# A change to a kernel

A Trainium2 kernel in Tile. Each change is traced through the code before it is run; then its result is given, and at the end why.

## The inputs

From the reference program:

~~~python
D_MODEL = 1024
BATCH = 1
SEQ = 512
DEPTH = 2
MEM_LEN = 256
MLA_HEADS = 6
MLA_NOPE = 64
MLA_ROPE = 32
MLA_V = 64
MLA_Q_RANK = 256
MLA_KV_RANK = 128
ROPE_THETA = 10000.0
DIFF_HEADS = 6
DIFF_HD = 32
MOBA_HEADS = 4
MOBA_HD = 64
MOBA_BLOCK = 256
MOBA_TOPK = 3
MOBA_Q_CHUNK = 32
Q_BLOCK = 128
CROSS_HEADS = 4
CROSS_HD = D_MODEL // CROSS_HEADS
D_FF = 4 * D_MODEL
EPS = 1e-6
NEG = -1e30
N_ALIBI = DIFF_HEADS + MOBA_HEADS
C_Q = MLA_Q_RANK
C_KV = MLA_KV_RANK
C_KR = MLA_ROPE
C_DIFF = DIFF_HEADS * 2 * DIFF_HD
C_MOBA = MOBA_HEADS * MOBA_HD
D_IN = C_Q + C_KV + C_KR + 3 * C_DIFF + 3 * C_MOBA
D_MIX = MLA_HEADS * MLA_V + DIFF_HEADS * 2 * DIFF_HD + MOBA_HEADS * MOBA_HD
kernel_name = "hymba_style_mla_diff_moba_trunk"
_drawn_inputs = setup_inputs
def setup_inputs(seed: int = 0) -> dict:
    key = jax.random.key(seed)
    k = jax.random.split(key, 24)
    L = DEPTH
    f32 = jnp.float32
    nrm = lambda kk, shape, scale: jax.random.normal(kk, shape, f32) * scale
    gain = lambda kk, shape: 1.0 + 0.02 * jax.random.normal(kk, shape, f32)
    offset = jax.random.randint(k[2], (BATCH, 1), 0, 1024, dtype=jnp.int32)
    positions = offset + jnp.arange(SEQ, dtype=jnp.int32)[None, :]
    return {
        "x": nrm(k[0], (BATCH, SEQ, D_MODEL), 1.0),
        "mem": nrm(k[1], (BATCH, MEM_LEN, D_MODEL), 1.0),
        "positions": positions,
        "attn_norm": gain(k[3], (L, D_MODEL)),
        "w_in": nrm(k[4], (L, D_MODEL, D_IN), D_MODEL ** -0.5),
        "mla_q_norm": gain(k[5], (L, MLA_Q_RANK)),
        "mla_w_uq": nrm(k[6], (L, MLA_Q_RANK, MLA_HEADS * (MLA_NOPE + MLA_ROPE)), MLA_Q_RANK ** -0.5),
        "mla_kv_norm": gain(k[7], (L, MLA_KV_RANK)),
        "mla_w_ukv": nrm(k[8], (L, MLA_KV_RANK, MLA_HEADS * (MLA_NOPE + MLA_V)), MLA_KV_RANK ** -0.5),
        "diff_lambda_q1": nrm(k[9], (L, DIFF_HD), 0.1),
        "diff_lambda_k1": nrm(k[10], (L, DIFF_HD), 0.1),
        "diff_lambda_q2": nrm(k[11], (L, DIFF_HD), 0.1),
        "diff_lambda_k2": nrm(k[12], (L, DIFF_HD), 0.1),
        "diff_sub_norm": gain(k[13], (L, 2 * DIFF_HD)),
        "w_out": nrm(k[14], (L, D_MIX, D_MODEL), D_MIX ** -0.5),
        "cross_norm": gain(k[15], (L, D_MODEL)),
        "mem_norm": gain(k[16], (L, D_MODEL)),
        "cross_wq": nrm(k[17], (L, D_MODEL, D_MODEL), D_MODEL ** -0.5),
        "cross_wkv": nrm(k[18], (L, D_MODEL, 2 * D_MODEL), D_MODEL ** -0.5),
        "cross_wo": nrm(k[19], (L, D_MODEL, D_MODEL), D_MODEL ** -0.5),
        "mlp_norm": gain(k[20], (L, D_MODEL)),
        "mlp_w1": nrm(k[21], (L, D_MODEL, D_FF), D_MODEL ** -0.5),
        "mlp_w2": nrm(k[22], (L, D_FF, D_MODEL), D_FF ** -0.5),
        "final_norm": gain(k[23], (D_MODEL,)),
    }
def setup_inputs(seed=0):
    import zlib
    import numpy as np
    out = dict(_drawn_inputs(seed))
    spreads = {}
    factors = {'attn_norm': 3.059,
     'mla_q_norm': 8.0,
     'mla_kv_norm': 8.0,
     'diff_lambda_q1': 4.641,
     'diff_lambda_k1': 8.0,
     'diff_sub_norm': 5.104,
     'cross_norm': 8.0,
     'mem_norm': 8.0,
     'final_norm': 2.873}
    for name, (base, spread) in spreads.items():
        noise = np.random.default_rng([zlib.crc32(name.encode()), seed]).standard_normal(out[name].shape)
        drawn = base * np.exp(spread * noise) if base else spread * noise
        out[name] = __import__('jax').numpy.asarray(drawn.astype(out[name].dtype))
    for name, factor in factors.items():
        out[name] = (out[name] * factor).astype(out[name].dtype)
    return out
~~~

## The kernel

This version passes the check below. Parts that the changes do not touch are left out, as marked.

~~~python
import math
import numpy as np
import concourse.bass as bass
import concourse.tile as tile
from concourse import mybir
from concourse.masks import make_identity
F32 = mybir.dt.float32
F32R = mybir.dt.float32r
I32 = mybir.dt.int32
AF = mybir.ActivationFunctionType
ALU = mybir.AluOpType
P = 128
D = 1024
KT = 8
S = 512
NQ = 4
MEM = 256
L = 2
MLA_H = 6
DIFF_H = 6
MOBA_H = 4
EPS = 1e-6
MASK = -1e30
FAR = -2.56e32
TOP = 3.0e38
N_ALIBI = DIFF_H + MOBA_H
SLOPES = [float(np.float32(2.0 ** (-8.0 * (h + 1) / N_ALIBI))) for h in range(N_ALIBI)]
KEY_COL = [0, 512, 896, 1152, 1280]
# ... lines 29 to 34 left out
MAGIC = 12582912.0
class Filler:
    def __init__(self):
        self.todo = []
        self.over = {None}
    def add(self, name, steps, after=None):
        self.todo.append((name, steps, after))
    def step(self):
        try:
            return next(self.todo[0][1])
        except StopIteration:
            self.todo.pop(0)
            return 0
    def run(self, time):
        busy = False
        while self.todo and self.todo[0][2] in self.over and time > 0:
            time -= self.step()
            busy = True
        return busy
    def drain(self, name=None):
        while any(n == name for n, _, _ in self.todo) if name else self.todo:
            assert self.todo[0][2] in self.over
            self.step()
class Norm:
    def __init__(self):
        self.waiting = []
    def then(self, call):
        if self.waiting is None:
            call()
        else:
            self.waiting.append(call)
class Trunk:
    def __init__(self, nc, tc, pools, a, out):
        self.nc, self.tc, self.a, self.out = nc, tc, a, out
        self.const, self.sb, self.ps = pools
        self.n = 0
        self.label = "x"
        self.wcount = 0
        self.last_pe = None
        self.hooks = []
        self.fast_sums = False
    def name(self, s):
        self.n += 1
        return f"{s}_{self.label}_{self.n}"
    def pair(self, tag):
        return self.sb.tile([P, 2, S], F32R, tag=tag, name=self.name(tag), bufs=self.bufs[tag])
    def tmp(self):
        return self.sb.tile([P, S], F32, tag="tmp", name=self.name("tmp"), bufs=self.bufs["tmp"])
    def small(self, w):
        tag = "small" if w <= 8 else "tmp"
        w0 = 8 if w <= 8 else S
        return self.sb.tile([P, w0], F32, tag=tag, name=self.name("small"), bufs=self.bufs[tag])[:, :w]
    def psum(self, tag):
        return self.ps.tile([P, S], F32, tag=tag, name=self.name(tag), bufs=self.pbufs[tag])
    def split(self, hi, lo, x, gain=None):
        nc = self.nc
        if gain is None:
            nc.scalar.copy(hi, x)
            nc.vector.tensor_tensor(lo, x, hi.bitcast(F32), ALU.subtract)
        else:
            nc.scalar.activation(hi, x, AF.Copy, scale=gain)
            nc.vector.scalar_tensor_tensor(lo, x, gain, hi.bitcast(F32), ALU.mult, ALU.subtract)
    def weights(self, src):
        nc = self.nc
        n = src.shape[1]
        with self.tc.high_priority(offset=self.whp):
            raw = self.sb.tile([P, S], F32, tag="raw", name=self.name("raw"), bufs=self.bufs["raw"])[:, :n]
            nc.sync.dma_start(raw, src)
            w = self.pair("w")[:, :, :n]
            nc.scalar.copy(w[:, 0, :], raw)
            self.wcount += 1
            eng = nc.gpsimd if self.pool_lo(self.wcount) else nc.vector
            eng.tensor_tensor(w[:, 1, :], raw, w[:, 0, :].bitcast(F32), ALU.subtract)
        return w
    def pool_lo(self, n):
        return n % 2 == 0
    def in_order(self, ins, hold=True):
        if self.last_pe is not None and (hold and self.level >= 1 or self.level == 2):
            self.tc.add_manual_dep(ins.ins, self.last_pe,
                                   mybir.DependencyInfo(mybir.DependencyClass.NoSync, mybir.DependencyReason.DATA),
                                   reason="program order")
        self.last_pe = ins.ins.name
    def mm(self, out, lhs, rhs, start, stop, hold=True):
        self.in_order(self.nc.tensor.matmul(out, lhs, rhs, start=start, stop=stop), hold)
    def transpose(self, out, x):
        self.in_order(self.nc.tensor.transpose(out, x, self.ident))
    def mm3(self, out, lhs, rhs, first, last):
        mm = self.mm
        mm(out, lhs[0], rhs[0], start=first, stop=False, hold=False)
        mm(out, lhs[0], rhs[1], start=False, stop=False, hold=False)
        mm(out, lhs[1], rhs[0], start=False, stop=last, hold=False)
    def proj_steps(self, src, x, n=S, order=range(KT)):
        o = self.psum("mm")
        ws = {}
        for j, k in enumerate(order):
            if k // 4 not in ws:
                g = k // 4
                ws[g] = self.weights(src[:, g * S:(g + 1) * S])
            w = ws[k // 4]
            ks = slice(k % 4 * P, (k % 4 + 1) * P)
            self.mm3(o[:, :n], (w[:, 0, ks], w[:, 1, ks]), x(k), j == 0, j == KT - 1)
            self.tick(n / S)
            yield 3 * n / 2.4
        return o
    def proj(self, src, x, n=S, order=range(KT)):
        return self.run_all(self.proj_steps(src, x, n, order))
    def after(self, ticks, call):
        self.hooks.append([ticks, call])
    def tick(self, n=1):
        for h in self.hooks:
            h[0] -= n
        while any(h[0] <= 0 for h in self.hooks):
            h = next(h for h in self.hooks if h[0] <= 0)
            self.hooks.remove(h)
            h[1]()
    def flush(self):
        while self.hooks:
            self.tick(min(h[0] for h in self.hooks))
    @staticmethod
    def run_all(steps):
        while True:
            try:
                next(steps)
            except StopIteration as e:
                return e.value
    def rsqrt(self, out, x, cols):
        nc = self.nc
        y = self.small(cols)
        nc.gpsimd.tensor_tensor(y, x, self.mhalf[:, :cols], ALU.pow)
        z = self.small(cols)
        nc.vector.tensor_tensor(z, y, y, ALU.mult)
        nc.vector.tensor_tensor(z, z, x, ALU.mult)
        nc.vector.tensor_scalar(z, z, -0.5, 1.5, ALU.mult, ALU.add)
        nc.vector.tensor_tensor(out, y, z, ALU.mult)
    def column_sums(self, sq, ones, ntok, w):
        o = self.psum("t")
        for j in range(ntok):
            self.mm(o[:, j * w:(j + 1) * w], sq[:, j * P:(j + 1) * P], ones, True, True)
        return o
    def row_bcast(self, col, ntok, heads=1, tag="t"):
        o = self.psum(tag)
        if heads > 1:
            w = self.tmp()
            g = ntok * heads
            self.nc.vector.tensor_copy(w.rearrange("p (g d) -> p g d", g=g),
                                       col[:, :g].unsqueeze(2).to_broadcast([P, g, P // heads]))
        for j in range(ntok):
            if heads == 1:
                src = col[:, j:j + 1].to_broadcast([P, P])
            else:
                src = w[:, j * P:(j + 1) * P]
            self.transpose(o[:, j * P:(j + 1) * P], src)
        return o
    def rms_cols(self, sq, ntok, width, bufs):
        ms = self.column_sums(sq, self.ones2, ntok, 2)
        v = self.small(NQ)
        self.nc.vector.tensor_scalar(v[:, :ntok], ms[:, :2 * ntok:2], 1.0 / width, EPS, ALU.mult, ALU.add)
        r = self.sb.tile([P, NQ], F32, tag=f"rcol{bufs}", name=self.name("rcol"), bufs=bufs)
        self.rsqrt(r[:, :ntok], v[:, :ntok], ntok)
        return r
    def norm(self, sq, ntok, bufs):
        n = Norm()
        def columns():
            n.col = self.rms_cols(sq, ntok, D, bufs)
            self.after(self.chain, rows)
        def rows():
            b = self.row_bcast(n.col, ntok)
            w = ntok * P
            n.rows = self.sb.tile([P, w], F32, tag=f"rows{bufs}", name=self.name("rows"), bufs=bufs)
            self.nc.scalar.copy(n.rows, b[:, :w])
            for call in n.waiting:
                call()
            n.waiting = None
        self.after(3, columns)
        return n
    def sum_squares_start(self):
        self.sq = None
    def sum_squares_add(self, x, last):
        nc = self.nc
        s = self.tmp()
        n = x.shape[1]
        nc.scalar.activation(s[:, :n], x, AF.Square)
        if self.sq is not None:
            eng = nc.vector if last or self.fast_sums else nc.gpsimd
            eng.tensor_tensor(s[:, :n], s[:, :n], self.sq[:, :n], ALU.add)
        self.sq = s
    def norm_input(self, k, gain, tag="A"):
        p = self.pair(tag)
        x = self.h[k]
        self.split(p[:, 0, :], p[:, 1, :], x, gain[:, k:k + 1])
        self.sum_squares_add(x, k == KT - 1)
        return p
    def setup(self):
        nc, a, const = self.nc, self.a, self.const
        self.h = []
        for k in range(KT):
            t = const.tile([P, S], F32, name=f"h{k}")
            nc.scalar.dma_start(t, a["xT"][k])
            self.h.append(t)
        self.ident = const.tile([P, P], F32, name="ident")
        make_identity(nc, self.ident)
        self.ones2 = const.tile([P, 2], F32, name="ones2")
        nc.vector.memset(self.ones2, 1.0)
        self.halves = const.tile([P, 2], F32, name="halves")
        nc.vector.memset(self.halves, 0.0)
        nc.vector.memset(self.halves[0:64, 0:1], 1.0)
        nc.vector.memset(self.halves[64:128, 1:2], 1.0)
        self.mhalf = const.tile([P, 8], F32, name="mhalf")
        nc.vector.memset(self.mhalf, -0.5)
        self.gains = {}
        for name, w in (("g_attn", L * KT), ("g_q", L * 2), ("g_kv", L), ("g_sub", L), ("g_cross", L * KT),
                        ("g_mem", L * KT), ("g_mlp", L * KT), ("g_final", KT)):
            t = const.tile([P, w], F32, name=name)
            nc.gpsimd.dma_start(t, a[name])
            self.gains[name] = t
        for l in range(L):
            li = 0.8 - 0.6 * math.exp(-0.3 * l)
            g = self.gains["g_sub"][:, l:l + 1]
            nc.vector.tensor_scalar_mul(g, g, 1.0 - li)
        self.qscale = const.tile([P, 5], F32, name="qscale")
        for t in range(5):
            for e in range(2):
                h = 2 * t + e
                d = 32 if t < 3 else 64
                nc.vector.memset(self.qscale[64 * e:64 * e + 64, t:t + 1], d ** -0.5 / SLOPES[h])
    def setup_lambda(self):
# ... lines 261 to 270 left out
        self.neg_lam = const.tile([P, L], F32, name="neg_lam")
# ... lines 272 to 276 left out
    def setup_rotary(self):
        nc, const = self.nc, self.const
        pc = self.pos_col = const.tile([P, NQ], I32, name="pos_col")
        nc.gpsimd.dma_start(pc, self.a["pos_col"])
        inv = const.tile([P, 16], F32, name="inv")
        for j in range(16):
            nc.gpsimd.memset(inv[:, j:j + 1], INV[j])
        pf = const.tile([P, NQ], F32, name="pos_f")
# ... lines 285 to 291 left out
        high, low = self.small(64), self.small(64)
        nc.vector.tensor_scalar(high, turns, 1.0 / 2048.0, MAGIC, ALU.mult, ALU.add)
        nc.vector.tensor_scalar(high, high, MAGIC, 2048.0, ALU.subtract, ALU.mult)
        nc.vector.tensor_tensor(low, turns, high, ALU.subtract)
        r = ang
        for c in (PI2_1, PI2_2, PI2_3):
            for part in (high, low):
                r2 = self.small(64)
                nc.vector.scalar_tensor_tensor(r2, part, -c, r, ALU.mult, ALU.add)
                r = r2
        again = self.small(64)
        nc.vector.tensor_scalar(again, r, 1.0 / (2 * math.pi), MAGIC, ALU.mult, ALU.add)
        nc.vector.tensor_scalar_sub(again, again, MAGIC)
        for c in (PI2_1, PI2_2, PI2_3):
            r2 = self.small(64)
            nc.vector.scalar_tensor_tensor(r2, again, -c, r, ALU.mult, ALU.add)
            r = r2
        rc = self.small(64)
        nc.vector.tensor_scalar(rc, r, math.pi, -math.pi, ALU.min, ALU.max)
        sin, cos, ab = self.small(64), self.small(64), self.small(64)
        nc.scalar.activation(sin, rc, AF.Sin)
        nc.vector.scalar_tensor_tensor(ab, rc, -1.0, rc, ALU.mult, ALU.min)
        nc.vector.tensor_scalar_add(ab, ab, math.pi / 2)
        nc.scalar.activation(cos, ab, AF.Sin)
        nsin = self.small(64)
        nc.vector.tensor_scalar_mul(nsin, sin, -1.0)
        def v(t):
            return t.rearrange("p (i f) -> p i f", f=16)
        def table(name, groups, scale):
            t = self.tmp().rearrange("p (i c) -> p i c", c=P)
            for j, src in enumerate(groups):
                dst = t[:, :, 16 * j:16 * j + 16]
                if src is None:
                    nc.vector.memset(dst, scale)
                else:
                    nc.vector.tensor_scalar_mul(dst, v(src), scale)
            def turn():
                o = self.psum("t")
                for i in range(NQ):
                    self.transpose(o[:, i * P:(i + 1) * P], t[:, i, :])
                nc.scalar.copy(res, o)
            res = const.tile([P, S], F32, name=name)
            self.after(12, turn)
            return res
        rope = [cos, cos, nsin, sin]
        one = [None] * 4
        sc = 96.0 ** -0.5
        self.tab_q = table("tab_q", one + rope, sc)
        self.tab_k = table("tab_k", [nsin, sin, nsin, sin, cos, cos, cos, cos], 1.0)
    def setup_distances(self):
        nc, a, const = self.nc, self.a, self.const
        pc = self.pos_col
        tri = const.tile([P, S], F32, name="causal")
        nc.gpsimd.memset(tri, 0.0)
        nc.gpsimd.affine_select(tri[:, S - P:], tri[:, S - P:], [[-1, P]], ALU.is_ge, MASK, base=0,
                                channel_multiplier=1)
        self.causal = tri
        pr = self.sb.tile([P, S], I32, tag="tmp", name="pos_row", bufs=self.bufs["tmp"])
        nc.gpsimd.dma_start(pr, a["pos_row"].to_broadcast([P, S]))
        parts = []
        for src, w, kind in ((pr, S, "row"), (pc, NQ, "col")):
            got = []
            for op, arg in ((ALU.arith_shift_right, 12), (ALU.bitwise_and, 4095)):
                if kind == "row":
                    i = self.sb.tile([P, S], I32, tag="tmp", name=self.name("pi"), bufs=self.bufs["tmp"])
                    f = self.tmp()
                else:
                    i = const.tile([P, NQ], I32, name=self.name("pi"))
                    f = const.tile([P, NQ], F32, name=self.name("pf"))
                nc.vector.tensor_single_scalar(i, src, arg, op)
                nc.vector.tensor_copy(f, i)
                got.append(f)
            parts.append(got)
        (rh, rl), (ch, cl) = parts
        self.dneg = []
        for i in range(NQ):
            n = (i + 1) * P
            d = const.tile([P, n], F32, name=f"dneg{i}")
            t = self.tmp()
            nc.vector.tensor_scalar(t[:, :n], rh[:, :n], ch[:, i:i + 1], 4096.0, ALU.subtract, ALU.mult)
            u = self.tmp()
            nc.vector.scalar_tensor_tensor(u[:, :n], rl[:, :n], cl[:, i:i + 1], t[:, :n], ALU.subtract, ALU.add)
            nc.vector.scalar_tensor_tensor(d, u[:, :n], -1.0, u[:, :n], ALU.mult, ALU.min)
            nc.gpsimd.affine_select(d[:, n - P:], d[:, n - P:], [[-1, P]], ALU.is_ge, FAR, base=0,
                                    channel_multiplier=1)
            self.dneg.append(d)
    def evict_values(self, ps):
        nc = self.nc
        v = self.pair("B").rearrange("p a s -> p (a s)").rearrange("p (t j d) -> p t j d", j=4, d=64)
        src = ps.rearrange("p (t e d) -> p t e d", e=2, d=64)
        hi, lo = v[:, :, 0::3, :], v[:, :, 1:3, :]
        nc.scalar.copy(hi, src)
        nc.vector.tensor_tensor(lo, src, hi.bitcast(F32), ALU.subtract)
        return v
    def scores(self, i, q, k, bias, slope):
        nc = self.nc
        n = (i + 1) * P
        s = self.psum("s")
        qs = slice(i * P, (i + 1) * P)
        self.mm3(s[:, :n], (q(0, qs), q(1, qs)), (k(0, slice(0, n)), k(1, slice(0, n))), True, True)
        t = self.tmp()
        st = self.small(2)
        nc.vector.tensor_tensor_reduce(out=t[:, :n], in0=s[:, :n], in1=bias, scale=-slope, scalar=TOP,
                                       op0=ALU.add, op1=ALU.min, accum_out=st[:, 0:1])
        nc.scalar.activation(t[:, :n], t[:, :n], AF.Exp, bias=st[:, 0:1], scale=-1.0, accum_out=st[:, 1:2])
        return t, st[:, 1:2]
# ... lines 398 to 413 left out
    def prob_tile(self):
        return self.sb.tile([P, 2, KEY_COL[NQ]], F32R, tag="pt", name=self.name("pt"), bufs=self.bufs["pt"])
    def mix(self, v, e, pt, o):
        nc = self.nc
        ps = self.psum("o")
        for j in range(NQ):
            lhs = v()[:, j, 2 * e:2 * e + 2, :].rearrange("p a d -> p (a d)")
            for part in range(2):
                self.mm(ps[:, j * P:], lhs, pt[:, part, KEY_COL[j]:KEY_COL[j + 1]], j == 0 and part == 0,
                        j == NQ - 1 and part == 1)
        mine, other = (slice(0, 64), slice(64, 128)) if e == 0 else (slice(64, 128), slice(0, 64))
        t = self.tmp()
        nc.scalar.copy(t[mine, :], ps[other, :])
        nc.vector.tensor_tensor(o[mine, :], ps[mine, :], t[mine, :], ALU.add)
    def finish_pair(self, o):
        p = self.pair("B")
        self.split(p[:, 0, :], p[:, 1, :], o)
        return p
    def head_units(self, maps, bias, slope, v, e, o, mixed, done=None):
        nc = self.nc
        st = {}
        def start(i):
            n = (i + 1) * P
            got = [self.scores(i, q, k, bias(i), slope) for q, k in maps]
            t, sm = got[0]
            if len(maps) == 1:
                r = self.small(1)
                nc.vector.reciprocal(r, sm)
                nc.vector.tensor_scalar_mul(t[:, :n], t[:, :n], r)
            else:
                t2, s2 = got[1]
                nc.vector.scalar_tensor_tensor(t[:, :n], t2[:, :n], mixed(i, sm, s2), t[:, :n], ALU.mult, ALU.add)
            st[i] = t
        def finish(i):
            if i == 0:
                st["pt"] = self.prob_tile()
            self.transpose_probs(i, st[i], st["pt"])
        def tail():
            self.mix(v, e, st["pt"], o())
            if done is not None:
                done()
        return [(lambda i=i: start(i), lambda i=i: finish(i), tail if i == NQ - 1 else None) for i in range(NQ)]
    def pipeline(self, units, fill, fill_time):
        started, tails = [], []
        for u in units + [None] * (self.skew + 1):
            late = tails
            tails = []
            if u is not None:
                u[0]()
                started.append(u)
            if not fill.run(fill_time):
                self.tick(2)
            if len(started) > self.skew or (u is None and started):
                _, finish, tail = started.pop(0)
                finish()
                if tail is not None:
                    tails.append(tail)
            for t in late:
                t()
        for t in tails:
            t()
    def mixer(self, l):
        nc, a = self.nc, self.a
        hn = self.hn
        outs = [None] * KT
        fill = Filler()
        def x(k):
            return hn[k][:, 0, :], hn[k][:, 1, :]
        def latent_steps(srcs, gain, width):
            cs = []
            sq = None
            for j, src in enumerate(srcs):
                ps = yield from self.proj_steps(src, x)
                c = self.tmp()
                nc.scalar.copy(c, ps)
                s = self.tmp()
                nc.scalar.activation(s, c, AF.Square)
                if sq is not None:
                    nc.vector.tensor_tensor(s, s, sq, ALU.add)
                sq = s
                cs.append(c)
            res = [None] * len(cs)
            def columns():
                ms = self.column_sums(sq, self.ones2, NQ, 2)
                v, f = self.small(NQ), self.small(NQ)
                nc.vector.tensor_tensor(v, self.hnorm.col, self.hnorm.col, ALU.mult)
                nc.vector.scalar_tensor_tensor(v, v, 1.0 / width, ms[:, :2 * NQ:2], ALU.mult, ALU.mult)
                nc.vector.tensor_scalar_add(v, v, EPS)
                self.rsqrt(f, v, NQ)
                nc.vector.tensor_tensor(f, f, self.hnorm.col, ALU.mult)
                self.after(self.chain, lambda: rows(f))
            def rows(f):
                b = self.row_bcast(f, NQ)
                for j, c in enumerate(cs):
                    nc.vector.scalar_tensor_tensor(c, c, gain[:, j:j + 1], b, ALU.mult, ALU.mult)
                    res[j] = self.pair("B")
                    self.split(res[j][:, 0, :], res[j][:, 1, :], c)
            self.after(2, lambda: self.hnorm.then(columns))
            return res
        def kv_steps():
            self.ckv = yield from latent_steps([a["w_in"][l, 0]], self.gains["g_kv"][:, l:l + 1], 128)
            ps = yield from self.proj_steps(a["w_in"][l, 1], x)
            t, u = self.tmp(), self.tmp()
            nc.vector.tensor_tensor(t[64:128], ps[64:128], self.tab_k[64:128], ALU.mult)
            nc.vector.tensor_tensor(u[64:128], ps[0:64], self.tab_k[0:64], ALU.mult)
            nc.vector.tensor_tensor(t[64:128], t[64:128], u[64:128], ALU.add)
            self.keys = []
            def keys():
                nc.vector.tensor_tensor(t[64:128], t[64:128], self.hnorm.rows[64:128], ALU.mult)
                for j in range(4):
                    kt = self.pair("B")
                    self.split(kt[64:128, 0, :], kt[64:128, 1, :], t[64:128])
                    self.keys.append(kt)
            self.hnorm.then(keys)
        def cq_steps():
            self.cq = yield from latent_steps([a["w_in"][l, 2], a["w_in"][l, 3]],
                                              self.gains["g_q"][:, 2 * l:2 * l + 2], 256)
        def mla_steps(p, got):
            while None in self.ckv + self.cq or not self.keys:
                self.tick()
            (ckv,), cq = self.ckv, self.cq
            ws = [self.weights(a["w_mla"][l, p, :, :4 * P]), self.weights(a["w_mla"][l, p, :, 4 * P:])]
            def wb(j):
                js = slice(j % 4 * P, (j % 4 + 1) * P)
                return ws[j // 4][:, 0, js], ws[j // 4][:, 1, js]
            ps = self.psum("mm")
            for i in range(NQ):
                isl = slice(i * P, (i + 1) * P)
                self.mm3(ps[:, isl], (ckv[:, 0, isl], ckv[:, 1, isl]), wb(5), True, True)
            got["v"] = self.evict_values(ps)
            self.tick(2)
            yield 1300
            ps = self.psum("mm")
            self.mm3(ps, wb(4), (ckv[:, 0, :], ckv[:, 1, :]), True, True)
            got["k"] = self.keys[2 * (p % 2):2 * (p % 2) + 2]
            for e, k in enumerate(got["k"]):
                self.split(k[0:64, 0, :], k[0:64, 1, :], ps[64 * e:64 * e + 64, :])
# ... lines 551 to 553 left out
            for e in range(2):
                ps = self.psum("mm")
                for j in range(2):
                    self.mm3(ps, wb(2 * e + j), (cq[j][:, 0, :], cq[j][:, 1, :]), j == 0, j == 1)
# ... lines 558 to 564 left out
        def mla_units(p, got):
            units = []
            oo = {}
            def o():
                if "o" not in oo:
                    oo["o"] = self.tmp()
                return oo["o"]
            def done():
                outs[p] = self.finish_pair(o())
            for e in range(2):
                def q(part, c, e=e):
                    return got["q"][e][:, part, c]
                def k(part, c, e=e):
                    return got["k"][e][:, part, c]
                units += self.head_units([(q, k)], lambda i: self.causal[:, S - (i + 1) * P:], 1.0,
                                         lambda: got["v"], e, o, None, done if e else None)
            return units
        def qk_steps(j, got, name, col=None):
            ps = yield from self.proj_steps(a["w_in"][l, j], x)
            def evict():
                t = self.tmp()
                if col is None:
                    nc.vector.tensor_tensor(t, ps, self.hnorm.rows, ALU.mult)
                else:
                    nc.vector.scalar_tensor_tensor(t, ps, self.qscale[:, col:col + 1], self.hnorm.rows, ALU.mult, ALU.mult)
                p = self.pair("B")
                self.split(p[:, 0, :], p[:, 1, :], t)
                got[name] = p
            self.hnorm.then(evict)
        def pair_steps(p, got):
            yield from qk_steps(5 + 3 * p, got, "q", p)
            yield from qk_steps(6 + 3 * p, got, "k")
            ps = yield from self.proj_steps(a["w_in"][l, 4 + 3 * p], x)
            def evict():
                t = self.tmp()
                nc.vector.tensor_tensor(t, ps, self.hnorm.rows, ALU.mult)
                self.after(2, lambda: turn(t))
            def turn(t):
                vt = self.psum("t")
                for i in range(NQ):
                    self.transpose(vt[:, i * P:(i + 1) * P], t[:, i * P:(i + 1) * P])
                got["v"] = self.evict_values(vt)
            self.hnorm.then(evict)
        def pair_units(p, got):
            units = []
            oo = {}
            diff = p < 3
            d = 32 if diff else 64
            def o():
                if "o" not in oo:
                    oo["o"] = self.tmp()
                return oo["o"]
            def part_of(name, g):
                return lambda part, c: got[name][d * g:d * g + d, part, c]
            def r1():
                if "r1" not in oo:
                    oo["r1"] = self.sb.tile([P, 2 * NQ], F32, tag="r1", name=self.name("r1"), bufs=2)
                return oo["r1"]
            def mixed(e):
                def factor(i, s1, s2):
                    r = self.small(2)
                    nc.vector.reciprocal(r[:, 0:1], s2)
                    nc.vector.scalar_tensor_tensor(r[:, 1:2], r[:, 0:1], self.neg_lam[:, l:l + 1], s1, ALU.mult, ALU.mult)
                    nc.vector.reciprocal(r1()[:, 2 * i + e:2 * i + e + 1], s1)
                    return r[:, 1:2]
                return factor
            def done_diff():
                ot, r = o(), r1()
                sq = self.tmp()
                nc.scalar.activation(sq, ot, AF.Square)
                def columns():
                    ms = self.column_sums(sq, self.halves, NQ, 2)
                    vv, f = self.small(8), self.small(8)
                    nc.vector.tensor_tensor(vv, r, r, ALU.mult)
                    nc.vector.scalar_tensor_tensor(vv, vv, 1.0 / 64, ms[:, :8], ALU.mult, ALU.mult)
                    nc.vector.tensor_scalar_add(vv, vv, EPS)
                    self.rsqrt(f, vv, 8)
                    nc.vector.tensor_tensor(f, f, r, ALU.mult)
                    self.after(self.chain, lambda: scale(f))
                def scale(f):
                    fb = self.row_bcast(f, NQ, 2)
                    nc.vector.scalar_tensor_tensor(ot, ot, self.gains["g_sub"][:, l:l + 1], fb, ALU.mult, ALU.mult)
                    outs[3 + p] = self.finish_pair(ot)
                self.after(3, columns)
            def done():
                outs[3 + p] = self.finish_pair(o())
            for e in range(2):
                h = 2 * p + e
                if diff:
                    maps = [(part_of("q", 2 * e + m), part_of("k", 2 * e + m)) for m in range(2)]
                else:
                    maps = [(part_of("q", e), part_of("k", e))]
                last = (done_diff if diff else done) if e else None
                units += self.head_units(maps, lambda i: self.dneg[i], SLOPES[h], lambda: got["v"], e, o,
                                         mixed(e) if diff else None, last)
            return units
        got = {n: {} for n in "d0 d1 d2 m0 m1 m2 o0 o1".split()}
        steps = {"kv": kv_steps, "cq": cq_steps}
        units = {}
        for p in range(3):
            steps[f"d{p}"] = lambda p=p: pair_steps(p, got[f"d{p}"])
            steps[f"m{p}"] = lambda p=p: mla_steps(p, got[f"m{p}"])
            units[f"d{p}"], units[f"m{p}"] = pair_units(p, got[f"d{p}"]), mla_units(p, got[f"m{p}"])
        for p in range(2):
            steps[f"o{p}"] = lambda p=p: pair_steps(3 + p, got[f"o{p}"])
            units[f"o{p}"] = pair_units(3 + p, got[f"o{p}"])
        for n in self.fill_order.split():
            fill.add(n, steps[n](), "m0" if n == "m2" else None)
        fill.add("mem", self.cross_memory_steps(l))
        seq = []
        for n in self.unit_order.split():
            first = True
            for start, finish, tail in units[n]:
                if first:
                    start = lambda n=n, start=start: (fill.drain(n), start())
                    first = False
                seq.append((start, finish, tail))
            start, finish, tail = seq[-1]
            seq[-1] = (lambda n=n, start=start: (start(), fill.over.add(n))), finish, tail
        self.pipeline(seq, fill, self.fill_time)
        fill.drain()
        self.flush()
        return outs
    def add_to_h(self, m, ps):
        nc = self.nc
        nc.vector.tensor_tensor(self.h[m], ps, self.h[m], ALU.add)
    def output(self, w, outs, gain, order=range(KT)):
        self.sum_squares_start()
        hn = []
        for m in range(KT):
            ps = self.proj(w[m], lambda k: (outs[k][:, 0, :], outs[k][:, 1, :]), S, order)
            self.add_to_h(m, ps)
            hn.append(self.norm_input(m, gain))
        self.hn = hn
        self.hnorm = self.norm(self.sq, NQ, 2)
    def cross_memory_steps(self, l):
        nc, a = self.nc, self.a
        mem = []
        self.sum_squares_start()
        for j in range(4):
            raw = self.sb.tile([P, S], F32, tag="raw", name=self.name("mem"), bufs=self.bufs["raw"])
            nc.sync.dma_start(raw, a["memT"][j])
            p = self.pair("A").rearrange("p a (k m) -> p a k m", m=MEM)
            for i in range(2):
                k = 2 * j + i
                src = raw[:, i * MEM:(i + 1) * MEM]
                self.split(p[:, 0, i, :], p[:, 1, i, :], src, self.gains["g_mem"][:, l * KT + k:l * KT + k + 1])
                if l == 0:
                    self.sum_squares_add(src, True)
                mem.append((p[:, 0, i, :], p[:, 1, i, :]))
            yield 0
        if l == 0:
            self.mem_norm = self.norm(self.sq, 2, 1)
        norm = self.mem_norm
        keys, vals = [], [[None, None], [None, None]]
        for m in range(0, KT, 2):
            p = self.pair("B").rearrange("p a (k m) -> p a k m", m=MEM)
            for i in range(2):
                ps = yield from self.proj_steps(a["w_ck"][l, m + i], lambda k: mem[k], MEM)
                def evict(p=p, i=i, ps=ps):
                    t = self.tmp()
                    nc.vector.tensor_tensor(t[:, :MEM], ps[:, :MEM], norm.rows, ALU.mult)
                    self.split(p[:, 0, i, :], p[:, 1, i, :], t[:, :MEM])
                norm.then(evict)
                keys.append((p[:, 0, i, :], p[:, 1, i, :]))
        for c in range(4):
            ws = [self.weights(a["w_cv"][l, 4 * c + g]) for g in range(4)]
            for t in range(2):
                if c % 2 == 0:
# ... lines 734 to 752 left out
        def q_steps(h):
            for m in (2 * h, 2 * h + 1):
                ps = yield from self.proj_steps(a["w_cq"][l, m], lambda k: (hn[k][:, 0, :], hn[k][:, 1, :]))
                def evict(m=m, ps=ps):
                    t = self.tmp()
                    nc.vector.scalar_tensor_tensor(t, ps, 1.0 / 16.0, self.hnorm.rows, ALU.mult, ALU.mult)
                    q = qs[m] = self.pair("B")
                    self.split(q[:, 0, :], q[:, 1, :], t)
                self.hnorm.then(evict)
# ... lines 762 to 771 left out
    def cross_units(self, h, qs, outs):
        nc = self.nc
        st = {}
        def start(g):
            q = qs[2 * h], qs[2 * h + 1]
            s = self.psum("s")
            for i in range(2):
                ts = slice((2 * g + i) * P, (2 * g + i + 1) * P)
                for d in range(2):
                    self.mm3(s[:, i * MEM:(i + 1) * MEM], (q[d][:, 0, ts], q[d][:, 1, ts]), self.ckeys[2 * h + d],
                             d == 0, d == 1)
            nm, sm, r = self.small(2), self.small(2), self.small(2)
            nc.vector.tensor_reduce(nm, s.rearrange("p (i m) -> p i m", m=MEM), mybir.AxisListType.X, ALU.max,
                                    negate=True)
            e = st[g] = self.tmp()
            for i in range(2):
                ms = slice(i * MEM, (i + 1) * MEM)
                nc.scalar.activation(e[:, ms], s[:, ms], AF.Exp, bias=nm[:, i:i + 1], scale=1.0,
                                     accum_out=sm[:, i:i + 1])
            nc.vector.reciprocal(r, sm)
            for i in range(2):
                ms = slice(i * MEM, (i + 1) * MEM)
                nc.vector.tensor_scalar_mul(e[:, ms], e[:, ms], r[:, i:i + 1])
        def finish(g):
            if g == 0:
                st["pt"] = self.prob_tile()
            e, pt = st[g], st["pt"]
            o = self.psum("t")
            for i in range(2):
                for t in range(2):
                    self.transpose(o[:, (2 * t + i) * P:(2 * t + i + 1) * P],
                                   e[:, i * MEM + t * P:i * MEM + (t + 1) * P])
            ov = o.rearrange("p (t q) -> p t q", t=2)
            hi, lo = (pt[:, part, :2 * S].rearrange("p (t q) -> p t q", t=2)[:, :, g * 256:(g + 1) * 256]
                      for part in range(2))
            nc.scalar.copy(hi, ov)
            nc.vector.tensor_tensor(lo, ov, hi.bitcast(F32), ALU.subtract)
        def tail():
            pt = st["pt"]
            for d in range(2):
                ps = self.psum("o")
                cs = slice((h % 2) * 256 + d * P, (h % 2) * 256 + (d + 1) * P)
                for t in range(2):
                    v = self.cvals[t][h // 2]
                    self.mm3(ps, (v[:, 0, cs], v[:, 1, cs]),
                             (pt[:, 0, t * S:(t + 1) * S], pt[:, 1, t * S:(t + 1) * S]), t == 0, t == 1)
                p = outs[2 * h + d] = self.pair("B")
                self.split(p[:, 0, :], p[:, 1, :], ps)
        return [(lambda: start(0), lambda: finish(0), None), (lambda: start(1), lambda: finish(1), tail)]
    def mlp(self, l, gain):
        nc, a = self.nc, self.a
        hn = self.hn
        def up(c):
            acts = {}
            for m in range(KT):
                ps = self.proj(a["w1"][l, c * KT + m], lambda k: (hn[k][:, 0, :], hn[k][:, 1, :]))
                def evict(m=m, ps=ps):
                    t = self.tmp()
                    nc.vector.scalar_tensor_tensor(t, ps, 0.0, self.hnorm.rows, ALU.max, ALU.mult)
                    s = self.tmp()
                    nc.scalar.activation(s, t, AF.Square)
                    p = acts[m] = self.pair("B")
                    self.split(p[:, 0, :], p[:, 1, :], s)
                self.hnorm.then(evict)
            return acts
        def down(c, acts):
            last = c == 3
            if last:
                self.sum_squares_start()
                self.hn = []
            for m in range(KT):
                ps = self.proj(a["w2"][l, c, m], lambda k: (acts[k][:, 0, :], acts[k][:, 1, :]))
                self.add_to_h(m, ps)
                if last:
                    if gain is None:
                        self.sum_squares_add(self.h[m], m == KT - 1)
                    else:
                        self.hn.append(self.norm_input(m, gain))
        acts = up(0)
        for c in range(4):
            nxt = up(c + 1) if c < 3 else None
            down(c, acts)
            acts = nxt
        self.hnorm = self.norm(self.sq, NQ, 2)
    def run(self):
        nc = self.nc
        self.bufs = {"A": 8, "B": 19, "tmp": 10, "small": 40, "raw": 4, "w": 4,
                     "pt": 2}
        self.fill_order = "d0 cq kv m0 d1 m1 d2 m2 o0 o1"
        self.unit_order = "d0 m0 d1 m1 d2 m2 o0 o1"
        self.skew = 2
        self.fill_time = 1800
        self.cross_fill_time = 5000
        self.chain = 7
        self.level = 1
        self.whp = 0
        self.pbufs = {"mm": 3, "s": 2, "t": 2, "o": 1}
        self.setup()
        g = self.gains
        self.sum_squares_start()
        self.fast_sums = True
        self.hn = [self.norm_input(k, g["g_attn"][:, :KT]) for k in range(KT)]
        self.fast_sums = False
        self.hnorm = self.norm(self.sq, NQ, 2)
        self.after(7, self.setup_rotary)
        self.after(9, self.setup_distances)
        self.after(12, self.setup_lambda)
        for l in range(L):
            gs = slice(l * KT, (l + 1) * KT)
            outs = self.mixer(l)
            self.output(self.a["w_out"][l], outs, g["g_cross"][:, gs], (3, 0, 4, 1, 5, 2, 6, 7))
            outs = self.cross(l)
            self.output(self.a["w_co"][l], outs, g["g_mlp"][:, gs])
            self.mlp(l, g["g_attn"][:, (l + 1) * KT:(l + 2) * KT] if l + 1 < L else None)
        self.flush()
        for k in range(KT):
            t = self.tmp()
            nc.vector.scalar_tensor_tensor(t, self.h[k], g["g_final"][:, k:k + 1], self.hnorm.rows, ALU.mult, ALU.mult)
            nc.sync.dma_start(self.out[k], t)
INV = [float(v) for v in np.array(
# ... lines 892 to 897 left out
    def tiles(w):
        k, m = w.shape
        return np.ascontiguousarray(
            w.reshape(k // P, P, m // P, P).transpose(2, 1, 0, 3).reshape(m // P, P, k))
    def cols(w, n):
        return np.ascontiguousarray(w.reshape(L, n, P).transpose(2, 0, 1).reshape(P, L * n))
# ... lines 904 to 925 left out
    a["w_in"] = np.stack([tiles(f["w_in"][l][:, order]) for l in range(L)])
# ... lines 927 to 942 left out
    def per_layer(w):
        return np.stack([tiles(w[l]) for l in range(L)])
# ... lines 945 to 952 left out
def build(nc, tc, a, out):
    with tc.tile_pool(name="const", bufs=1) as const, tc.tile_pool(name="sb", bufs=1) as sb, \
            tc.tile_pool(name="ps", bufs=1, space=bass.MemoryType.PSUM) as ps:
        Trunk(nc, tc, (const, sb, ps), a, out).run()
def kernel(**inputs):
# ... lines 958 to 961 left out
    a = {k: nc.dram_tensor(k, v.shape, mybir.dt.from_np(v.dtype), kind="ExternalInput").ap()
         for k, v in arrays.items()}
    out = nc.dram_tensor("outT", (KT, P, S), F32, kind="ExternalOutput").ap()
# ... lines 965 to 970 left out
~~~

## The check

Each version is built for the chip and then run in the instruction-level simulator with its race detector on. The run must end, and the outputs must be finite and agree with the reference within bounds. A version can fail by a data race, a semaphore race, a deadlock, NaN or inf, wrong values, a read of memory that it has not written, or a refusal by the build. The simulator fills memory that was never written with NaN and refuses most reads of bytes that still belong to an earlier tile. Tile gives a tile its slot at its first write; tiles of one tag take their slots in the order in which the code first writes them, while other ready work may be reordered; a deadlock over slots is found when the kernel is built. The race detector takes semaphore waits and drains, with what follows from them, as order. Queue order serves between TensorE's matmuls and transposes, except in the row-tile case below; on another engine it does not order a compute instruction's write after an earlier compute instruction's read, whatever the distance. It also counts as data races, when nothing orders them, two engines on one PSUM bank and 32-partition quadrant, reads included; two matmuls from different row tiles of one tiling mode into one bank and quadrant; and two Pool instructions in which different Q7 cores both read or both write the same 16 partitions, the cores being counted from each operand's start partition. A wait on an engine's compute instruction covers its earlier compute instructions. Most reads of SBUF or PSUM bytes last written under another tensor's name are refused, padding included.

## Change 1, to the kernel above

~~~diff
--- before.py
+++ after.py
@@ -55,7 +55,7 @@
         while any(n == name for n, _, _ in self.todo) if name else self.todo:
             assert self.todo[0][2] in self.over
             self.step()
-class Norm:
+class Later:
     def __init__(self):
         self.waiting = []
     def then(self, call):
@@ -63,6 +63,10 @@
             call()
         else:
             self.waiting.append(call)
+    def here(self):
+        for call in self.waiting:
+            call()
+        self.waiting = None
 class Trunk:
     def __init__(self, nc, tc, pools, a, out):
         self.nc, self.tc, self.a, self.out = nc, tc, a, out
@@ -72,6 +76,8 @@
         self.wcount = 0
         self.last_pe = None
         self.hooks = []
+        self.tables = Later()
+        self.ahead = []
         self.fast_sums = False
     def name(self, s):
         self.n += 1
@@ -97,7 +103,9 @@
     def weights(self, src):
         nc = self.nc
         n = src.shape[1]
-        with self.tc.high_priority(offset=self.whp):
+        if self.ahead:
+            return self.ahead.pop(0)
+        if True:
             raw = self.sb.tile([P, S], F32, tag="raw", name=self.name("raw"), bufs=self.bufs["raw"])[:, :n]
             nc.sync.dma_start(raw, src)
             w = self.pair("w")[:, :, :n]
@@ -106,6 +114,8 @@
             eng = nc.gpsimd if self.pool_lo(self.wcount) else nc.vector
             eng.tensor_tensor(w[:, 1, :], raw, w[:, 0, :].bitcast(F32), ALU.subtract)
         return w
+    def fetch_first(self, src, n):
+        self.ahead = [self.weights(src[:, j * S:(j + 1) * S]) for j in range(n)]
     def pool_lo(self, n):
         return n % 2 == 0
     def in_order(self, ins, hold=True):
@@ -171,19 +181,11 @@
         for j in range(ntok):
             self.mm(o[:, j * w:(j + 1) * w], sq[:, j * P:(j + 1) * P], ones, True, True)
         return o
-    def row_bcast(self, col, ntok, heads=1, tag="t"):
-        o = self.psum(tag)
-        if heads > 1:
-            w = self.tmp()
-            g = ntok * heads
-            self.nc.vector.tensor_copy(w.rearrange("p (g d) -> p g d", g=g),
-                                       col[:, :g].unsqueeze(2).to_broadcast([P, g, P // heads]))
+    def row_bcast(self, col, ntok):
+        o = self.psum("t")
         for j in range(ntok):
-            if heads == 1:
-                src = col[:, j:j + 1].to_broadcast([P, P])
-            else:
-                src = w[:, j * P:(j + 1) * P]
-            self.transpose(o[:, j * P:(j + 1) * P], src)
+            js = slice(j * P, (j + 1) * P)
+            self.transpose(o[:, js], col[:, js] if col.shape[1] > NQ else col[:, j:j + 1].to_broadcast([P, P]))
         return o
     def rms_cols(self, sq, ntok, width, bufs):
         ms = self.column_sums(sq, self.ones2, ntok, 2)
@@ -193,7 +195,7 @@
         self.rsqrt(r[:, :ntok], v[:, :ntok], ntok)
         return r
     def norm(self, sq, ntok, bufs):
-        n = Norm()
+        n = Later()
         def columns():
             n.col = self.rms_cols(sq, ntok, D, bufs)
             self.after(self.chain, rows)
@@ -202,9 +204,7 @@
             w = ntok * P
             n.rows = self.sb.tile([P, w], F32, tag=f"rows{bufs}", name=self.name("rows"), bufs=bufs)
             self.nc.scalar.copy(n.rows, b[:, :w])
-            for call in n.waiting:
-                call()
-            n.waiting = None
+            n.here()
         self.after(3, columns)
         return n
     def sum_squares_start(self):
@@ -317,7 +317,7 @@
         nc.vector.tensor_scalar_mul(nsin, sin, -1.0)
         def v(t):
             return t.rearrange("p (i f) -> p i f", f=16)
-        def table(name, groups, scale):
+        def table(name, groups, scale, last):
             t = self.tmp().rearrange("p (i c) -> p i c", c=P)
             for j, src in enumerate(groups):
                 dst = t[:, :, 16 * j:16 * j + 16]
@@ -330,14 +330,16 @@
                 for i in range(NQ):
                     self.transpose(o[:, i * P:(i + 1) * P], t[:, i, :])
                 nc.scalar.copy(res, o)
+                if last:
+                    self.tables.here()
             res = const.tile([P, S], F32, name=name)
             self.after(12, turn)
             return res
         rope = [cos, cos, nsin, sin]
         one = [None] * 4
         sc = 96.0 ** -0.5
-        self.tab_q = table("tab_q", one + rope, sc)
-        self.tab_k = table("tab_k", [nsin, sin, nsin, sin, cos, cos, cos, cos], 1.0)
+        self.tab_q = table("tab_q", one + rope, sc, False)
+        self.tab_k = table("tab_k", [nsin, sin, nsin, sin, cos, cos, cos, cos], 1.0, True)
     def setup_distances(self):
         nc, a, const = self.nc, self.a, self.const
         pc = self.pos_col
@@ -455,9 +457,9 @@
         return [(lambda i=i: start(i), lambda i=i: finish(i), tail if i == NQ - 1 else None) for i in range(NQ)]
     def pipeline(self, units, fill, fill_time):
         started, tails = [], []
-        for u in units + [None] * (self.skew + 1):
-            late = tails
-            tails = []
+        for u in units + [None] * (self.skew + self.tail_skew):
+            late = [t for n, t in tails if n <= 0]
+            tails = [(n - 1, t) for n, t in tails if n > 0]
             if u is not None:
                 u[0]()
                 started.append(u)
@@ -467,10 +469,10 @@
                 _, finish, tail = started.pop(0)
                 finish()
                 if tail is not None:
-                    tails.append(tail)
+                    tails.append((self.tail_skew - 1, tail))
             for t in late:
                 t()
-        for t in tails:
+        for _, t in tails:
             t()
     def mixer(self, l):
         nc, a = self.nc, self.a
@@ -513,18 +515,18 @@
         def kv_steps():
             self.ckv = yield from latent_steps([a["w_in"][l, 0]], self.gains["g_kv"][:, l:l + 1], 128)
             ps = yield from self.proj_steps(a["w_in"][l, 1], x)
-            t, u = self.tmp(), self.tmp()
-            nc.vector.tensor_tensor(t[64:128], ps[64:128], self.tab_k[64:128], ALU.mult)
-            nc.vector.tensor_tensor(u[64:128], ps[0:64], self.tab_k[0:64], ALU.mult)
-            nc.vector.tensor_tensor(t[64:128], t[64:128], u[64:128], ALU.add)
             self.keys = []
             def keys():
+                t, u = self.tmp(), self.tmp()
+                nc.vector.tensor_tensor(t[64:128], ps[64:128], self.tab_k[64:128], ALU.mult)
+                nc.vector.tensor_tensor(u[64:128], ps[0:64], self.tab_k[0:64], ALU.mult)
+                nc.vector.tensor_tensor(t[64:128], t[64:128], u[64:128], ALU.add)
                 nc.vector.tensor_tensor(t[64:128], t[64:128], self.hnorm.rows[64:128], ALU.mult)
                 for j in range(4):
                     kt = self.pair("B")
                     self.split(kt[64:128, 0, :], kt[64:128, 1, :], t[64:128])
                     self.keys.append(kt)
-            self.hnorm.then(keys)
+            self.hnorm.then(lambda: self.tables.then(keys))
         def cq_steps():
             self.cq = yield from latent_steps([a["w_in"][l, 2], a["w_in"][l, 3]],
                                               self.gains["g_q"][:, 2 * l:2 * l + 2], 256)
@@ -598,7 +600,7 @@
             def evict():
                 t = self.tmp()
                 nc.vector.tensor_tensor(t, ps, self.hnorm.rows, ALU.mult)
-                self.after(2, lambda: turn(t))
+                self.after(3, lambda: turn(t))
             def turn(t):
                 vt = self.psum("t")
                 for i in range(NQ):
@@ -640,9 +642,12 @@
                     nc.vector.tensor_scalar_add(vv, vv, EPS)
                     self.rsqrt(f, vv, 8)
                     nc.vector.tensor_tensor(f, f, r, ALU.mult)
-                    self.after(self.chain, lambda: scale(f))
-                def scale(f):
-                    fb = self.row_bcast(f, NQ, 2)
+                    w = self.tmp()
+                    nc.vector.tensor_copy(w.rearrange("p (g d) -> p g d", d=64),
+                                          f.unsqueeze(2).to_broadcast([P, 2 * NQ, 64]))
+                    self.after(self.chain, lambda: scale(w))
+                def scale(w):
+                    fb = self.row_bcast(w, NQ)
                     nc.vector.scalar_tensor_tensor(ot, ot, self.gains["g_sub"][:, l:l + 1], fb, ALU.mult, ALU.mult)
                     outs[3 + p] = self.finish_pair(ot)
                 self.after(3, columns)
@@ -702,7 +707,7 @@
         mem = []
         self.sum_squares_start()
         for j in range(4):
-            raw = self.sb.tile([P, S], F32, tag="raw", name=self.name("mem"), bufs=self.bufs["raw"])
+            raw = self.tmp()
             nc.sync.dma_start(raw, a["memT"][j])
             p = self.pair("A").rearrange("p a (k m) -> p a k m", m=MEM)
             for i in range(2):
@@ -857,15 +862,17 @@
         nc = self.nc
         self.bufs = {"A": 8, "B": 19, "tmp": 10, "small": 40, "raw": 4, "w": 4,
                      "pt": 2}
-        self.fill_order = "d0 cq kv m0 d1 m1 d2 m2 o0 o1"
+        self.fill_order = "kv cq d0 m0 d1 m1 d2 m2 o0 o1"
         self.unit_order = "d0 m0 d1 m1 d2 m2 o0 o1"
         self.skew = 2
         self.fill_time = 1800
         self.cross_fill_time = 5000
-        self.chain = 7
+        self.chain = 8
+        self.tail_skew = 2
         self.level = 1
         self.whp = 0
         self.pbufs = {"mm": 3, "s": 2, "t": 2, "o": 1}
+        self.fetch_first(self.a["w_in"][0, 0], 2)
         self.setup()
         g = self.gains
         self.sum_squares_start()
~~~

### Trace

1. Hunks in order.
- `Norm` becomes `Later` and gains `here()`.
- `self.tables` and `self.ahead` are added.
- `weights` returns from `ahead` first, and its priority block goes. `fetch_first` fills two `w` pairs.
- `row_bcast` loses `heads` and `tag`, and selects on `col.shape[1]`.
- `norm` calls `n.here()`.
- `table` takes `last` and fires `tables.here()`.
- `pipeline` delays tails by `tail_skew`.
- `keys` now does the whole rotary product, deferred on both norms and tables.
- `turn` of values waits 3 ticks instead of 2.
- `done_diff` builds the wide `w` (tag `tmp`) eight ticks early.
- Memory loads use tag `tmp` instead of `raw`.
- `fill_order` starts `kv cq d0`, `chain` is 8, `tail_skew` is 2, and `fetch_first` runs before `setup`.

2. Does the prefetch reach the right consumer? While `self.ahead = [self.weights(...) ...]` evaluates, `self.ahead` is still `[]`, so both calls load: columns 0:512 and 512:1024 of `w_in[0, 0]`. `bufs` and `wcount` exist already. `setup`, `norm_input` and the sums call no `weights`. The first unit runs `fill.drain("d0")`, whose first entry is `kv`, and `kv_steps` begins with `a["w_in"][l, 0]`. Its `k // 4` values 0 and 1 pop entry 0, then entry 1. The third call finds an empty list and loads normally. Two of four `w` slots are held meanwhile. Right weights, right order.

3. Layer 0 clock, one tick per projection step.
- Tick 3: `columns` of the norm.
- Tick 7: `setup_rotary`, whose two `turn` hooks fall at 19.
- Tick 8: first kv projection ends.
- Tick 9: distances.
- Tick 10: latent hook appends `columns` to the waiting list.
- Tick 11: `rows`, then `here()` runs `columns`, which sets `rows(f)` for 19.
- Tick 16: second kv projection ends. The norm is ready, tables are not, so `keys` waits.
- Tick 19: `turn` for `tab_q`, `turn` for `tab_k`, then `keys`, then `rows(f)`.

4. Could `keys` read a table before it is written? Both hooks have equal counts and `next(...)` takes the first in the list, so `tab_q` goes first, and `tables.here()` follows `nc.scalar.copy(res, o)` of `tab_k`. `self.tab_k` is assigned at tick 7, long before. Left where it was, the product would have been emitted at 16, before any writer; the deferral removes that. In layer 1 `waiting` is None and `keys` runs at once. `mla_steps` spins until `self.keys` is filled, so `tab_q` is also written by then.

5. Does the deferred `ps` starve tag `mm` (three slots)? Held at 17 to 19: the kv `ps` and the first cq `ps`. The kv latent `ps` was copied to `c`. The next tile comes at 25, after `keys` has been emitted. No cycle.

6. Mem projections tick 0.5 per step, four ticks per projection. The mem norm's `rows` is at 3 + 8 = 11. Projections end at 4, 8 and 12, and the fourth `mm` tile is first written after 12. Three are therefore the most held, and the eviction calls are emitted at 11. With full-width q or MLP projections, the ends are at 8 and 16, which leaves more room.

7. `tmp` has ten slots. Tick 9 is the new crowd: two table sources, latent `c` and `s`, and in `setup_distances` at most `pr`, `rh`, `i`, `f`, or `rh`, `rl`, `t`, `u`. That is 8. `setup_lambda` at tick 12 is left out in part; two tables and `c` are then live. cq adds `c1`, `c2` and `s`, with no score tiles yet.

8. `tmp` in the pipeline, with `w` now held for eight ticks (about three iterations). During a diff `start`: two waiting scores, `t`, `t2`, perhaps the previous `ot`, `w`, a value tile for three ticks, and an MLA `o`: 8. During `fill`: three scores, `ot`, `w`, `o`, and for memory `raw`, `s`, `sq`: 9. `sq` of `done_diff` dies before `w` has lasted. Lines 558 to 564 are left out, so their temporaries are uncounted; the visible total stays under ten.

9. Tail delay. A tail is appended as `(1, tail)`, becomes 0 in the next iteration and runs in the one after, once that iteration's `finish` is done. `pt` has two slots. For four-unit heads: finish(3) of A at i, B allocates at i+1, tail A at i+2, and the next allocation is at i+5. For cross heads of two units: h+1 allocates at i+1, tail h runs at i+2, h+2 allocates at i+3. Two are live at most. The ending has `skew + tail_skew` = 4 empty turns: two pop, the third ages, the fourth runs the last tail. Nothing is lost.

10. Tag `B`, 19 slots. The later tail keeps `v` one iteration longer, and `finish_pair` also comes one iteration later. The fill runs about three projection steps per iteration, and near the `m2` fill the live count is near the limit, with q allocation in left-out lines. The final MLA value tile and its `outs` tile exchange one for one, so the delay changes the count at one point by little. The total cannot be formed, so a slot cycle here stays possible but not shown.

11. `m2` overwrites keys 0 and 1. `fill.over.add("m0")` comes after the last `start`, where the scores are emitted; tails read only `v` and `pt`. The delay does not touch it.

12. `row_bcast`. The norm's `col` is `[P, 4]`, and the latent `f` is `small(4)`, so both take the broadcast branch. `w` is `[P, 512]` and takes slices. `w` as 8 groups of 64 equals the old `P // heads` layout, with group `2 * i + e`. Values are unchanged, and every column of `w` is written before the transposes. The vector copy has SBUF operands, legal.

13. Memory tiles in `tmp` are `[P, S]` F32, as `raw` was, fully loaded by DMA. Every semaphore is placed by the framework; no pool gains a byte, and PSUM tags are unchanged at eight banks. The value `turn` at three ticks still precedes its first tail, at least five iterations after the first start. `r1` is read three ticks after the tail, well before its two slots wrap.

14. Weighing: no certain fault found. The riskiest new access is `keys` reading `tab_k` and the held `ps`, closed by `self.tables.here()` after `nc.scalar.copy(res, o)`. The leftover risk is a slot deadlock on `B` or `tmp` through longer lifetimes and left-out allocations. The forecast is a pass.

Verdict before the run: it passes the check (chance of passing: 79 in 100).

### Result

The version passed the check.

## Why change 1 passed

A near version read memory that it had not written, or went out of bounds:

~~~text
RuntimeError: Attempt to read data for sbuf tensor tab_k_301 (id: 76) accessed memory that's uninitialized
~~~

From that version to this one (the hunks that bear on the fault; 3 others are left out):

~~~diff
--- before.py
+++ after.py
@@ -64,4 +64,8 @@
         else:
             self.waiting.append(call)
+    def here(self):
+        for call in self.waiting:
+            call()
+        self.waiting = None
 class Trunk:
     def __init__(self, nc, tc, pools, a, out):
@@ -73,4 +77,5 @@
         self.last_pe = None
         self.hooks = []
+        self.tables = Later()
         self.ahead = []
         self.fast_sums = False
@@ -315,5 +318,5 @@
         def v(t):
             return t.rearrange("p (i f) -> p i f", f=16)
-        def table(name, groups, scale):
+        def table(name, groups, scale, last):
             t = self.tmp().rearrange("p (i c) -> p i c", c=P)
             for j, src in enumerate(groups):
@@ -328,4 +331,6 @@
                     self.transpose(o[:, i * P:(i + 1) * P], t[:, i, :])
                 nc.scalar.copy(res, o)
+                if last:
+                    self.tables.here()
             res = const.tile([P, S], F32, name=name)
             self.after(12, turn)
@@ -334,6 +339,6 @@
         one = [None] * 4
         sc = 96.0 ** -0.5
-        self.tab_q = table("tab_q", one + rope, sc)
-        self.tab_k = table("tab_k", [nsin, sin, nsin, sin, cos, cos, cos, cos], 1.0)
+        self.tab_q = table("tab_q", one + rope, sc, False)
+        self.tab_k = table("tab_k", [nsin, sin, nsin, sin, cos, cos, cos, cos], 1.0, True)
     def setup_distances(self):
         nc, a, const = self.nc, self.a, self.const
@@ -511,10 +516,10 @@
             self.ckv = yield from latent_steps([a["w_in"][l, 0]], self.gains["g_kv"][:, l:l + 1], 128)
             ps = yield from self.proj_steps(a["w_in"][l, 1], x)
-            t, u = self.tmp(), self.tmp()
-            nc.vector.tensor_tensor(t[64:128], ps[64:128], self.tab_k[64:128], ALU.mult)
-            nc.vector.tensor_tensor(u[64:128], ps[0:64], self.tab_k[0:64], ALU.mult)
-            nc.vector.tensor_tensor(t[64:128], t[64:128], u[64:128], ALU.add)
             self.keys = []
             def keys():
+                t, u = self.tmp(), self.tmp()
+                nc.vector.tensor_tensor(t[64:128], ps[64:128], self.tab_k[64:128], ALU.mult)
+                nc.vector.tensor_tensor(u[64:128], ps[0:64], self.tab_k[0:64], ALU.mult)
+                nc.vector.tensor_tensor(t[64:128], t[64:128], u[64:128], ALU.add)
                 nc.vector.tensor_tensor(t[64:128], t[64:128], self.hnorm.rows[64:128], ALU.mult)
                 for j in range(4):
@@ -522,5 +527,5 @@
                     self.split(kt[64:128, 0, :], kt[64:128, 1, :], t[64:128])
                     self.keys.append(kt)
-            self.hnorm.then(keys)
+            self.hnorm.then(lambda: self.tables.then(keys))
         def cq_steps():
             self.cq = yield from latent_steps([a["w_in"][l, 2], a["w_in"][l, 3]],
~~~

The easiest place to break was layer 0's rotary key product, because `fill_order` now starts with `kv`. `setup_rotary` runs at tick 7, and its `self.after(12, turn)` puts the writes of both tables at tick 19. The second kv projection ends at tick 16. In the passing kernel, `d0` and `cq` came first, 24 and 16 ticks, so that projection ended at about tick 56, long after the tables.

The near version emitted `nc.vector.tensor_tensor(t[64:128], ps[64:128], self.tab_k[64:128], ALU.mult)` straight after the projection, at tick 16. The name `self.tab_k` already existed, but `nc.scalar.copy(res, o)` had not been emitted, so no dependency on it could be drawn. The message names `tab_k_301` as uninitialized, which fits exactly.

This version moves both table reads into `keys` and registers `self.hnorm.then(lambda: self.tables.then(keys))`. `self.tables.here()` runs only after the copy of `tab_k`, and the `tab_q` hook stands before it in the list. `mla_steps` ticks until `self.keys` is filled. The deciding rule comes from the check: a version can fail by a read of memory that it has not written, and a VectorE `tensor_tensor` may not read never-written memory. That the tick sets the order of emission comes from the code.

The trace in hindsight. The forecast was right. Steps 3 and 4 decided it: product at 16, tables at 19, and `self.tables.here()` after the copy. The near version's message confirms the sentence "before any writer". Steps 7, 8 and 10 left slot totals open because allocations in left-out lines were uncounted; the pass shows that the build found no slot cycle on `tmp` or `B`. The pass also settles the checker's view of the later tails in step 9. Nothing was run on a chip.

To carry over. When projections are reordered ahead of hook-driven setup, count ticks to each deferred writer and each emitted reader: a tile object that exists in Python may still have no write emitted for Tile to order a read behind.
